# A change to a kernel

A Trainium2 kernel in raw Bass. Each change is traced through the code before it is run; then its result is given, and at the end why.

## The inputs

From the reference program:

~~~python
D_MODEL = 1024
BATCH = 1
SEQ = 256
DEPTH = 2
CHUNK = 64
Q_BLOCK = 128
EPS = 1e-6
POOL_WIDTH = D_MODEL // 4
POOL_WINDOWS = (2, 4, 8, 16)
POOL_GROUPS = len(POOL_WINDOWS)
POOL_GROUP_DIM = POOL_WIDTH // POOL_GROUPS
FOX_HEAD_DIM = 64
FOX_WIDTH = D_MODEL - POOL_WIDTH
FOX_HEADS = FOX_WIDTH // FOX_HEAD_DIM
SB_WIDTH = D_MODEL // 2
SB_HEAD_DIM = 64
SB_HEADS = SB_WIDTH // SB_HEAD_DIM
MLSTM_WIDTH = D_MODEL - SB_WIDTH
MLSTM_HEADS = 4
MLSTM_HEAD_DIM = MLSTM_WIDTH // MLSTM_HEADS
CONV_WIDTH = 4
D_FF = 7 * D_MODEL // 2
N_EXPERTS = 8
TOP_K = 2
EXPERT_ROWS = 128
EVEN_IN = POOL_WIDTH + 3 * FOX_WIDTH + FOX_HEADS
ODD_IN = 3 * SB_WIDTH + 4 * MLSTM_WIDTH + 2 * MLSTM_HEADS
kernel_name = 'hybrid_pool_fox_stickbreak_mlstm_moe_trunk'
F32 = jnp.float32
_drawn_inputs = setup_inputs
def setup_inputs(seed: int = 0) -> dict:
    key = jax.random.key(seed)
    ks = jax.random.split(key, 24)
    n_even = (DEPTH + 1) // 2
    n_odd = DEPTH // 2
    def dense(k, shape, fan_in):
        return jax.random.normal(k, shape, F32) * fan_in ** -0.5
    def gain(k, shape):
        return 1.0 + 0.1 * jax.random.normal(k, shape, F32)
    return {
        'x': jax.random.normal(ks[0], (BATCH, SEQ, D_MODEL), F32),
        'norm_mix_g': gain(ks[1], (DEPTH, D_MODEL)),
        'norm_ffn_g': gain(ks[2], (DEPTH, D_MODEL)),
        'norm_final_g': gain(ks[3], (D_MODEL,)),
        'ev_w_in': dense(ks[4], (n_even, D_MODEL, EVEN_IN), D_MODEL),
        'ev_b_forget': jax.random.uniform(ks[5], (n_even, FOX_HEADS), F32, 1.0, 6.0),
        'ev_pool_w': dense(ks[6], (n_even, POOL_GROUPS, POOL_GROUP_DIM, POOL_GROUP_DIM), POOL_GROUP_DIM),
        'ev_pool_scale': gain(ks[7], (n_even, POOL_WIDTH)),
        'ev_w_out': dense(ks[8], (n_even, D_MODEL, D_MODEL), D_MODEL),
        'ffn_w_gate': dense(ks[9], (n_even, D_MODEL, D_FF), D_MODEL),
        'ffn_w_up': dense(ks[10], (n_even, D_MODEL, D_FF), D_MODEL),
        'ffn_w_down': dense(ks[11], (n_even, D_FF, D_MODEL), D_FF),
        'od_w_in': dense(ks[12], (n_odd, D_MODEL, ODD_IN), D_MODEL),
        'od_b_igate': 0.1 * jax.random.normal(ks[13], (n_odd, MLSTM_HEADS), F32),
        'od_b_fgate': jax.random.uniform(ks[14], (n_odd, MLSTM_HEADS), F32, 3.0, 6.0),
        'od_conv_w': dense(ks[15], (n_odd, CONV_WIDTH, 2 * MLSTM_WIDTH), CONV_WIDTH),
        'od_head_norm_g': gain(ks[16], (n_odd, MLSTM_HEADS, MLSTM_HEAD_DIM)),
        'od_w_out': dense(ks[17], (n_odd, D_MODEL, D_MODEL), D_MODEL),
        'moe_w_router': dense(ks[18], (n_odd, D_MODEL, N_EXPERTS), D_MODEL),
        'moe_w_gate': dense(ks[19], (n_odd, N_EXPERTS, D_MODEL, D_FF), D_MODEL),
        'moe_w_up': dense(ks[20], (n_odd, N_EXPERTS, D_MODEL, D_FF), D_MODEL),
        'moe_w_down': dense(ks[21], (n_odd, N_EXPERTS, D_FF, D_MODEL), D_FF),
    }
def setup_inputs(seed=0):
    import zlib
    import numpy as np
    out = dict(_drawn_inputs(seed))
    spreads = {}
    factors = {'od_b_igate': 200.0}
    for name, (base, spread) in spreads.items():
        noise = np.random.default_rng([zlib.crc32(name.encode()), seed]).standard_normal(out[name].shape)
        drawn = base * np.exp(spread * noise) if base else spread * noise
        out[name] = __import__('jax').numpy.asarray(drawn.astype(out[name].dtype))
    for name, factor in factors.items():
        out[name] = (out[name] * factor).astype(out[name].dtype)
    return out
~~~

## The kernel

This version passes the check below. Parts that the changes do not touch are left out, as marked.

~~~python
from contextlib import ExitStack
import numpy as np
import concourse.bass as bass
from concourse import mybir
F32 = mybir.dt.float32
F32R = mybir.dt.float32r
I32 = mybir.dt.int32
ALU = mybir.AluOpType
ACT = mybir.ActivationFunctionType
AX = mybir.AxisListType.X
P = 128
SEQ = 256
T = SEQ // P
DM = 1024
DK = DM // P
# ... lines 16 to 18 left out
HD = 64
# ... lines 20 to 36 left out
SPLITS = 3
# ... lines 38 to 40 left out
WO_PIECES = 4
FFN_PIECES = 6 * NCH
N_WO0 = EVEN_PIECES
N_FFN = N_WO0 + WO_PIECES
# ... lines 45 to 94 left out
    ti, to = np.meshgrid(np.arange(SEQ), np.arange(SEQ), indexing="ij")
# ... lines 96 to 106 left out
    def fill(self, name, bank, signals=1):
        self.count[bank] += 1
        self.signals[bank] += signals
        self.uses[name] = (bank, self.count[bank], self.signals[bank])
# ... lines 111 to 144 left out
FFN_ORDER = []
for _c in range(NCH + 1):
    if _c < NCH:
        FFN_ORDER += [("g", _c, 0), ("u", _c, 0), ("g", _c, 1), ("u", _c, 1)]
    if _c:
        FFN_ORDER += [("d", _c - 1, 0), ("d", _c - 1, 1)]
def ends_a_fill(key):
# ... lines 152 to 158 stand in the diff
EXPERT_PIECES = len(EXPERT_ORDER)
assert EXPERT_PIECES == 2 * FULLS
def piece_size(key):
    kind, part, _ = key
    return PIECE if kind == "d" else PARTS[part][1]
def ends_a_product(key):
    kind, part, k = key
    if kind == "d":
# ... lines 167 to 183 left out
    before = (turn - 1) % TURNS
# ... lines 185 to 187 left out
DN = DM // NQ
# ... lines 189 to 193 left out
def plan_banks():
    banks = Banks()
# ... lines 196 to 216 left out
            if n == POOL_AT:
                banks.fill(("pool", g2), 4 + g2)
            if n == POOL_AT + 1:
                banks.fill(("poolmix", g2), 4 + g2)
    for t in range(T):
        for nh in range(2):
            banks.fill(("wout", 0, 2 * t + nh), 6 - 2 * t + nh)
# ... lines 224 to 230 stand in the diff
    banks.fill("mgate_rows", 5)
    banks.fill("mgate", 4)
    for n in range(len(ODD_JOBS)):
        banks.fill(("odd", n), 6 + n % 2)
        if n == ODD_SUMS_AFTER:
            banks.fill("mcum", 2)
        if n in ODD_ROWS_AFTER:
# ... lines 238 to 269 left out
    before = list(banks.count), list(banks.signals)
# ... lines 271 to 282 left out
def build_trunk(nc, x_d, w, cst_d, out_d):
    uses, bank_fills_per_item, bank_signals_per_item = plan_banks()
    with ExitStack() as ctx:
        def sb(name, shape, dt=F32):
            return ctx.enter_context(nc.sbuf_tensor(name, shape, dt))
        def sem(name):
            return ctx.enter_context(nc.semaphore(name))
# ... lines 290 to 299 left out
        def ps(use):
            return bank[uses[use][0]][:, :]
        def filled(use, item=0):
            b, _, n = uses[use]
            return s_filled[b], n + item * bank_signals_per_item[b]
        def drained(use, item=0):
            b, n, _ = uses[use]
            return s_drained[b], n + item * bank_fills_per_item[b]
        def fill_sem(use):
            return s_filled[uses[use][0]]
        def drain_sem(use):
            return s_drained[uses[use][0]]
        def open_bank(pe, use, item=0):
            b, n, _ = uses[use]
            if n > 1:
                pe.wait_ge(s_drained[b], n - 1 + item * bank_fills_per_item[b])
        raw = sb("raw", [P, RAW, PIECE])
        ring_at = nc.sbuf_base - RAW * PIECE * 4
        high = sb("high", [P, SPLITS, PIECE], F32R)
        low = sb("low", [P, SPLITS, PIECE], F32R)
        mix_h = sb("mix_h", [P, DK, SEQ], F32R)
        mix_h_at = nc.sbuf_base - DK * SEQ * 4
        mix_l = sb("mix_l", [P, DK, SEQ], F32R)
        assert nc.sbuf_base == ring_at + RING * 4
# ... lines 324 to 332 stand in the diff
        vec = sb("vec", [P, V_ALL])
        few_rows = sb("few_rows", [16, SEQ])
        w_small = sb("w_small", [P, DK, S_ALL])
        ws_h = sb("ws_h", [P, DK, S_ALL], F32R)
        ws_l = sb("ws_l", [P, DK, S_ALL], F32R)
        b_fgate = sb("b_fgate", [P, FOX_H])
        b_mgate = sb("b_mgate", [P, 2 * ML_H])
        ssq = sb("ssq", [P, 5, T, 2])
        inv_ms = sb("inv_ms", [P, 5, T])
        rstd = sb("rstd", [P, 5, T])
        unread = sb("unread", [P, T])
        route_i = sb("route_i", [1, 16], I32)
        s_cols = sb("s_cols", [P, S_COLS])
        arena = sb("arena", [P, ARENA])
        arena_at = nc.sbuf_base - ARENA * 4
        f_act_h = nc.alloc_sbuf_tensor_at("f_act_h", [P, 8, SEQ], F32R, offset=arena_at)
        f_act_l = nc.alloc_sbuf_tensor_at("f_act_l", [P, 8, SEQ], F32R, offset=arena_at + 8 * SEQ * 4)
        sel_all = nc.alloc_sbuf_tensor_at("sel_all", [P, T, NE * SLOTS], F32R,
                                          offset=arena_at + (NE + 1) * DK * SLOTS * 4)
        expert_rows = nc.alloc_sbuf_tensor_at("expert_rows", [P, 2 * DK * SEQ], F32, offset=ht_at)
        hn_h = ht_h[:, :, :].rearrange("p (t k) c -> p t (k c)", t=T)
        hn_l = ht_l[:, :, :].rearrange("p (t k) c -> p t (k c)", t=T)
        mq_in = nc.alloc_sbuf_tensor_at("mq_in", [P, 4, SEQ], F32, offset=mix_h_at + 4 * SEQ * 4)
        taken = [0, 0]
        def view(region, at, *shape):
            size = int(np.prod(shape))
            v = region[:, at:at + size]
            if len(shape) == 2:
                return v.rearrange("p (a b) -> p a b", a=shape[0])
            if len(shape) == 3:
# ... lines 363 to 375 left out
        frow = nc.alloc_sbuf_tensor_at("frow", [P, 384], F32R, offset=frow_at)
        fsel = nc.alloc_sbuf_tensor_at("fsel", [P, FOX_H], F32R, offset=frow_at + 4 * 384)
        fmask = nc.alloc_sbuf_tensor_at("fmask", [P, 384], F32R, offset=frow_at + 4 * (384 + 16))
        ident_r = nc.alloc_sbuf_tensor_at("ident_r", [P, P], F32R, offset=frow_at + 4 * (2 * 384 + 16))
        assert frow_at + 4 * (2 * 384 + 16 + P) <= arena_at + 4 * ARENA
        _, f_silu, f_v = layout(arena, (16, SEQ), (2, SEQ), (2, SEQ))
# ... lines 382 to 391 left out
        sgt = nc.alloc_sbuf_tensor_at("sgt", [P, NG, SEQ], F32R, offset=arena_at + 4 * (
# ... lines 393 to 431 left out
        fact_ready = sem("fact_ready")
# ... lines 433 to 444 left out
        hn_ready = sem("hn_ready")
        dve_step = sem("dve_step")
        act_step = sem("act_step")
        fu_ready = sem("fu_ready")
        fln_ready = sem("fln_ready")
        flf_ready = sem("flf_ready")
        frow_high = sem("frow_high")
# ... lines 452 to 458 stand in the diff
        mv_ones = sem("mv_ones")
        conv_ready = sem("conv_ready")
        conv_silu = sem("conv_silu")
        mr_ready = sem("mr_ready")
        mem_ready = sem("mem_ready")
        sbl_ready = sem("sbl_ready")
        sbsp_ready = sem("sbsp_ready")
# ... lines 466 to 486 left out
        def piece(buf, n, rows):
            return buf[:, raw_slot(n) if buf is raw else n % SPLITS, :].rearrange("p (k f) -> p k f", k=rows)
# ... lines 489 to 510 left out
        def product(key):
            kind, part, _ = key
# ... lines 513 to 525 left out
        def make_high(act, n):
            act.wait_ge(*raw_landed(n))
            if n == 0:
                for i in range(2):
                    nc.scalar.activation(first_halves(high)[i], first_halves(raw)[i], ACT.Copy).then_inc(high_ready, 1)
                return
            if n >= SPLITS:
                act.wait_ge(*used(n - SPLITS))
            nc.scalar.activation(high[:, n % SPLITS, :], raw[:, raw_slot(n), :], ACT.Copy).then_inc(high_ready, 1)
# ... lines 535 to 538 left out
        def first_high(act, i):
            act.wait_ge(*raw_landed(0))
            nc.scalar.activation(first_halves(high)[i], first_halves(raw)[i], ACT.Copy).then_inc(high_ready, 1)
# ... lines 542 to 556 left out
        def job_target(job):
# ... lines 558 to 560 left out
            cols = slice(idx * SEQ, (idx + 1) * SEQ)
# ... lines 562 to 577 left out
        def _(sp):
# ... lines 579 to 594 left out
            def expert_piece(wt, j):
                kind, part, k = EXPERT_ORDER[j]
# ... lines 597 to 658 left out
            for t in range(T):
                for half in range(2):
                    cols = slice(half * 512, half * 512 + 512)
# ... lines 662 to 665 left out
        def _(pe):
# ... lines 667 to 680 left out
            def mm3(out, l_high, l_low, r_high, r_low, start, stop):
                mm(out, l_high, r_high, start=start, stop=False)
                mm(out, l_high, r_low, start=False, stop=False)
                return mm(out, l_low, r_high, start=False, stop=stop)
            def project(stage, n, jobs, base):
# ... lines 686 to 689 left out
                wh, wl = piece(high, base + n, DK), piece(low, base + n, DK)
# ... lines 691 to 703 left out
                last.then_inc(fill_sem(use), 1)
            def small_projection(use, col, width, j):
# ... lines 706 to 713 left out
                last.then_inc(fill_sem(rows), 1)
            def small_columns(use, width):
# ... lines 716 to 720 left out
                last.then_inc(fill_sem(use), 1)
            def prefix_sums(use, src, width):
# ... lines 723 to 725 left out
                mm(ps(use)[:, width:2 * width], u_inc, src[:, 1, :], start=False,
                   stop=True).then_inc(fill_sem(use), 1)
            def output_piece(layer, base, j, tiles=(0, 1)):
                output_quarters(layer, base, j, range(2 * tiles[0], 2 * tiles[-1] + 2))
            def output_quarters(layer, base, j, quarters):
                pe.wait_ge(*split_done(base + j))
                wh, wl = piece(high, base + j, 2), piece(low, base + j, 2)
                for n in quarters:
                    t, cols = n // 2, slice(n % 2 * 512, n % 2 * 512 + 512)
# ... lines 735 to 741 left out
                    if j == WO_PIECES - 1:
                        last.then_inc(fill_sem(use), 1)
# ... lines 744 to 747 left out
            def pool_windows(g2):
                use = ("pool", g2)
                open_bank(pe, use)
                for g in range(2):
                    grp = 2 * g2 + g
                    o = ps(use)[g * HD:(g + 1) * HD, :]
                    cols = slice(grp * HD, (grp + 1) * HD)
# ... lines 755 to 757 left out
                last.then_inc(fill_sem(use), 1)
            def pool_mix(g2):
                use = ("poolmix", g2)
                open_bank(pe, use)
                mm(ps(use)[:, 0:SEQ], pool_w[:, g2, :], pooled[:, g2, :], start=True, stop=True).then_inc(
                    fill_sem(use), 1)
            def pair_values(use, h, v, weights):
                open_bank(pe, use)
                outs = [ps(use)[i * HD:(i + 1) * HD, 0:SEQ] for i in range(2)]
                cols = [slice((h + i) * HD, (h + i + 1) * HD) for i in range(2)]
                for i in range(2):
                    mm(outs[i], v[:, 0, cols[i]], weights[i][:, 0:SEQ], start=True, stop=False)
                for i in range(2):
                    mm(outs[i][:, P:SEQ], v[:, 1, cols[i]], weights[i][:, SEQ:384], start=False, stop=True).then_inc(
                        fill_sem(use), 1)
            def head_rows(h):
                return slice((h % 2) * HD, (h % 2 + 1) * HD)
            def forget_rows():
                open_bank(pe, "frows")
                mm(ps("frows")[:, 0:SEQ], fnlf[:, 0, :], u_inc_ones, start=True, stop=False)
                mm(ps("frows")[:, P:SEQ], fnlf[:, 1, :], u_inc, start=False, stop=True).then_inc(fill_sem("frows"), 1)
            def fox_scores(h):
# ... lines 780 to 797 left out
                for a in pair:
                    rows = head_rows(a)
                    mm(ps(("fox_s", a))[:, P:384], fq[rows, a // 2, P:SEQ], fk[rows, a // 2, :], start=False,
                       stop=True).then_inc(fill_sem(("fox_s", a)), 1)
            def fox_turn(h):
# ... lines 803 to 807 left out
                last.then_inc(fill_sem(use), 1)
# ... lines 809 to 816 left out
            for n in range(EVEN_STEPS):
# ... lines 818 to 822 left out
                if n == 1:
                    pe.wait_ge(vec_loaded, 16 * 4)
                    open_bank(pe, "vectors")
                    nc.tensor.transpose(ps("vectors")[:, 0:V_ALL], vec_rows[:, :], ident[0:V_ALL, 0:V_ALL]).then_inc(
                        fill_sem("vectors"), 1)
# ... lines 828 to 846 left out
                    pe.wait_ge(*drained(("even", POOL_JOB)))
                    for g2 in range(2):
                        pool_windows(g2)
                if n == POOL_AT + 1:
                    for g2 in range(2):
                        pe.wait_ge(*drained(("pool", g2)))
                        pool_mix(g2)
            for t in range(T):
# ... lines 855 to 874 stand in the diff
                pe.wait_ge(fact_ready, 4 * c + 2 * h + 2)
                for q in quarters:
                    t, cols = q // 2, slice(q % 2 * 512, q % 2 * 512 + 512)
                    if c == 0 and h == 0:
                        open_bank(pe, ("fdown", q))
                    for k in range(2):
                        a = (c % 2) * 4 + 2 * h + k
                        last = mm3(ps(("fdown", q)), f_act_h[:, a, t * P:(t + 1) * P], f_act_l[:, a, t * P:(t + 1) * P],
                                   wh[:, k, cols], wl[:, k, cols], c == 0 and h == 0 and k == 0,
                                   c == NCH - 1 and h == 1 and k == 1)
                    if c == NCH - 1 and h == 1:
                        last.then_inc(fill_sem(("fdown", q)), 1)
                return last
            for j, key in enumerate(FFN_ORDER[:-2]):
                kind, c, h = key
                pe.wait_ge(*split_done(N_FFN + j))
                last = ffn_down(N_FFN + j, c, h) if kind == "d" else ffn_gate_up(N_FFN + j, kind, c, h)
                if key in FFN_COUNTED:
                    last.then_inc(ffn_piece_used, 1)
            for t in range(T):
                for j in range(FFN_PIECES - 2, FFN_PIECES):
                    pe.wait_ge(*split_done(N_FFN + j))
                    last = ffn_down(N_FFN + j, *FFN_ORDER[j][1:], range(2 * t, 2 * t + 2))
# ... lines 898 to 901 left out
            def gate_rows(h):
                use = ("mrow", h)
                open_bank(pe, use)
# ... lines 905 to 910 left out
                last.then_inc(fill_sem(use), 1)
            def rows_to_columns():
                open_bank(pe, "mr")
# ... lines 914 to 918 left out
                last.then_inc(fill_sem("mr"), 1)
            def stick_scores(g):
# ... lines 921 to 928 left out
                for a in pair:
                    rows = head_rows(a)
                    mm(ps(("sb_z", a))[:, SEQ:384], sk[rows, a // 2, P:SEQ], sq[rows, a // 2, P:SEQ], start=True,
                       stop=True).then_inc(fill_sem(("sb_z", a)), 1)
            def stick_later(a):
# ... lines 934 to 939 left out
                mm(ps(use)[:, SEQ:384], l_str, sp_h[:, SEQ:384], start=True, stop=True).then_inc(fill_sem(use), 1)
# ... lines 941 to 945 left out
            def ml_scores(h):
# ... lines 947 to 951 left out
                mm(ps(use)[:, SEQ:384], mqk[:, 4 + h, P:SEQ], mqk[:, h, P:SEQ], start=True, stop=True).then_inc(
                    fill_sem(use), 1)
            def ml_values(h):
# ... lines 955 to 964 left out
                mm(o[:, 1, :], wt[:, SEQ:384], mv[:, ML_H + h, :], start=False, stop=True).then_inc(fill_sem(use), 1)
# ... lines 966 to 994 left out
            for h in range(ML_H):
# ... lines 996 to 1000 left out
                last.then_inc(fill_sem(use), 1)
# ... lines 1002 to 1008 left out
            def turned_rows(t):
                for half in range(2):
# ... lines 1011 to 1016 left out
                    last.then_inc(fill_sem(use), 1)
            def partial_logits(t):
                use = ("rparts", t)
                open_bank(pe, use)
                for half in range(2):
                    pe.wait_ge(*drained(("xt", t, half)))
                    for q in range(NQ):
# ... lines 1024 to 1026 left out
                        if half:
                            ins.then_inc(fill_sem(use), 1)
# ... lines 1029 to 1038 left out
            last.then_inc(fill_sem("router"), 1)
# ... lines 1040 to 1050 left out
            def expert_gate_up(j, item):
                key = EXPERT_ORDER[j]
                kind, part, k = key
# ... lines 1054 to 1097 left out
            def gather(half, k):
# ... lines 1099 to 1111 left out
                last.then_inc(fill_sem(use), 1)
            def combine(item):
# ... lines 1114 to 1117 left out
                for t in range(T):
                    for r in range(NG):
                        for part in (y_h, y_l):
                            first, final = r == 0 and part is y_h, r == NG - 1 and part is y_l
                            for q in range(NQ):
# ... lines 1123 to 1128 left out
                                if t == T - 1 and final:
                                    last.then_inc(fill_sem(use), 1)
            def expert_item(item, first=False):
                for j, key in enumerate(EXPERT_ORDER):
                    kind, part, k = key
# ... lines 1134 to 1186 left out
        def _(act):
# ... lines 1188 to 1192 left out
            def mix_high_part(chunk, use, scale=1.0):
                act.wait_ge(*filled(use))
                fn(mix_h[:, chunk, :], ps(use)[:, 0:SEQ], ACT.Copy, scale=scale).then_inc(mix_high, 1)
            def squares(j, added=None):
                if added is not None:
                    fn(unread[:, :], inv_ms[:, j - 1, :], ACT.Sqrt)
                for t in range(T):
                    if j == 0:
                        fn(hn[:, t, :], x[:, t, :], ACT.Square, accum_out=ssq[:, j, t, 0:1]).then_inc(ssq_ready, 1)
                    else:
                        for half in range(2):
# ... lines 1204 to 1207 left out
                            cols = slice(half * 512, half * 512 + 512)
# ... lines 1209 to 1212 left out
            def norm_banks(j, first=0, last=4):
                for i in range(first, last):
                    act.wait_ge(*filled(("norm", j, i)))
                    fn(ht_h[:, 2 * i:2 * i + 2, :], ps(("norm", j, i)).rearrange("p (k c) -> p k c", k=2),
                       ACT.Copy).then_inc(ht_high, 1)
# ... lines 1218 to 1230 left out
            fn(ws_h[:, :, :], w_small[:, :, :], ACT.Copy).then_inc(ws_high, 1)
            def fox_exp(h):
# ... lines 1233 to 1235 left out
                fn(fp[:, h % 4, P:384], ps(use)[:, P:384], ACT.Exp, bias=fmax[:, h, 1:2],
                   accum_out=fsum[:, h, 1:2]).then_inc(drain_sem(use), 1)
            def fox_turned(h):
                use = ("fox_pt", h)
                act.wait_ge(*filled(use))
                fn(fpt[:, h % 4, :], ps(use)[:, 0:384], ACT.Copy).then_inc(drain_sem(use), 1)
            for n in range(EVEN_STEPS):
# ... lines 1243 to 1249 left out
                if n % 2 and n < len(EVEN_JOBS):
                    act.wait_ge(*filled(("even", n)))
                    dst, scale, shape = job_target(EVEN_JOBS[n])
                    fn(dst, shape(ps(("even", n))), ACT.Copy, scale=scale).then_inc(drain_sem(("even", n)), 1)
                if n == EVEN_STEPS - 2:
                    fox_turned(FOX_TURNS[n] + 1)
                high_parts(n + SPLITS)
                if n == EVEN_SUMS_AFTER:
                    act.wait_ge(*filled("frows"))
                    fn(frow[:, 0:P], ps("frows")[:, 0:P], ACT.Copy)
                    fn(frow[:, P:384], ps("frows")[:, 0:SEQ], ACT.Copy).then_inc(frow_high, 1)
                    act.wait_ge(cst_loaded, 16)
                    fn(ident_r[:, :], ident, ACT.Copy)
                    fn(fmask[:, 0:P], cst[:, C_CM + P:C_CM + 2 * P], ACT.Copy)
                    fn(fmask[:, P:384], cst[:, C_CM:C_CM + 2 * P], ACT.Copy).then_inc(fmask_ready, 1)
                if n in FOX_TURNS and n < EVEN_STEPS - 2:
                    fox_turned(FOX_TURNS[n] + 1)
                if n in FOX_SCORES:
                    for i in range(2):
                        fox_exp(FOX_SCORES[n] + i)
# ... lines 1270 to 1291 stand in the diff
                        act_high_pair(c, h)
            high_parts(N_ODD)
            squares(2, ("fdown",))
            norm_banks(2)
            high_parts(N_ODD + 1, 2)
            log_of_1_plus_exp(me, mu_ready, 1, mln_ready)
            def stick_logs(g):
                for a in (g, g + 1):
# ... lines 1300 to 1319 left out
            for n in range(len(ODD_JOBS)):
                if n not in DVE_ODD_JOBS:
                    act.wait_ge(*filled(("odd", n)))
                    dst, scale, shape = job_target(ODD_JOBS[n])
                    func = ACT.Sigmoid if ODD_JOBS[n][1] == "mo" else ACT.Copy
                    fn(dst, shape(ps(("odd", n))), func, scale=scale).then_inc(drain_sem(("odd", n)), 1)
# ... lines 1326 to 1329 left out
                high_parts(N_ODD + n + SPLITS)
                if n in SB_LATER:
                    stick_weights(SB_LATER[n])
                if n == SILU_AT:
                    act.wait_ge(conv_ready, 8)
                    for half in range(2):
                        v = mqk[:, 4 * half:4 * half + 4, :]
                        fn(v, v, ACT.Silu).then_inc(conv_silu, 1)
# ... lines 1338 to 1353 left out
            def squares_of_router(t, half):
                act.wait_ge(*drained(("wout", 1, 2 * t + half)))
                cols = slice(half * 512, half * 512 + 512)
                fn(hn[:, t, cols], x[:, t, cols], ACT.Square, accum_out=ssq[:, 3, t, half:half + 1]).then_inc(
                    ssq_ready, 1)
            def scaled_high(t, cols):
                fn(hn_h[:, t, cols], x[:, t, cols], ACT.Copy, scale=rstd[:, 3, t:t + 1]).then_inc(hn_high, 1)
# ... lines 1361 to 1371 left out
            fn(xt[:, 0, 0:4, :].rearrange("p k c -> p (k c)"), ps(("xt", 0, 0)), ACT.Copy).then_inc(
                drain_sem(("xt", 0, 0)), 1)
            squares_of_router(1, 1)
            for t in range(T):
                act.wait_ge(*filled(("rparts", t)))
                fn(xt_parts[:, t, :], ps(("rparts", t))[:, 0:P], ACT.Copy).then_inc(drain_sem(("rparts", t)), 1)
# ... lines 1378 to 1383 left out
            def gathered_rows(half, k):
                use = ("gather", half, k)
                act.wait_ge(*filled(use))
                fn(xg_all[:, half * FIRST_ITEMS:(half + 1) * FIRST_ITEMS, k, :],
                   ps(use)[:, 0:GATHERED].rearrange("p (i s) -> p i s", i=FIRST_ITEMS), ACT.Copy,
                   scale=vec[:, V_GAIN + k:V_GAIN + k + 1]).then_inc(drain_sem(use), 1)
            def gate_silu(part, item):
                for r in range(NG):
# ... lines 1392 to 1395 left out
                    fn(m_silu[:, r, 0:WIDTHS[part]], ps(use)[:, 0:WIDTHS[part]], ACT.Silu).then_inc(drain_sem(use), 1)
            def expert_item(item, first=False):
# ... lines 1398 to 1401 left out
                for half in range(2):
# ... lines 1403 to 1405 left out
                    fn(sgt[:, 2 * half:2 * half + rows, :],
                       ps(use)[:, 0:rows * SEQ].rearrange("p (r c) -> p r c", r=rows), ACT.Copy).then_inc(
                           drain_sem(use), 1)
                gate_silu(1, item)
                for r in DOWN_ORDER:
                    use = ("md", r)
                    act.wait_ge(*filled(use, item))
                    fn(y_h[:, r, :], ps(use)[:, 0:DN], ACT.Copy).then_inc(y_high, 1)
# ... lines 1414 to 1426 left out
        def _(pool):
# ... lines 1428 to 1450 left out
            def mask_diagonals(v, mask, s):
                blocks = v.rearrange("p (b c) -> p b c", b=3)[:, 0:3:2, :]
                nc.gpsimd.tensor_tensor(blocks, blocks, mask[:, None, :].to_broadcast([P, 2, P]),
                                        ALU.mult).then_inc(s, 1)
# ... lines 1455 to 1470 left out
        def _(dve):
# ... lines 1472 to 1483 left out
            def norm_rows(j, t):
                norm_factor(j, t)
                dve.wait_ge(g_loaded, 16 * (j + 1))
                for half in range(2):
                    cols = slice(half * 512, half * 512 + 512)
                    V.scalar_tensor_tensor(hn[:, t, cols], x[:, t, cols], rstd[:, j, t:t + 1], g_row[:, cols], ALU.mult,
                                           ALU.mult).then_inc(hn_ready, 1)
            def norm_banks(j, first=0, last=4):
                for i in range(first, last):
                    dve.wait_ge(ht_high, 4 * j + i + 1)
                    V.tensor_tensor(ht_l[:, 2 * i:2 * i + 2, :], ps(("norm", j, i)).rearrange("p (k c) -> p k c", k=2),
                                    ht_h[:, 2 * i:2 * i + 2, :].bitcast(F32), ALU.subtract).then_inc(
                                        drain_sem(("norm", j, i)), 1)
            def copy_rows(use, width):
                rows = use + "_rows"
                dve.wait_ge(*filled(rows))
                V.tensor_copy(few_rows[0:width, :], ps(rows)[0:width, 0:SEQ]).then_inc(drain_sem(rows), 1)
            def low_parts(first, count=1):
                for n in range(first, first + count):
                    make_low(dve, n)
            def mix_low_part(chunk, use, number, scale=1.0):
                if number:
                    dve.wait_ge(mix_high, number)
                V.scalar_tensor_tensor(mix_l[:, chunk, :], ps(use)[:, 0:SEQ], scale, mix_h[:, chunk, :].bitcast(F32),
                                       ALU.mult, ALU.subtract).then_inc(drain_sem(use), 1)
            def drain_job(stage, jobs, n):
                dve.wait_ge(*filled((stage, n)))
                dst, scale, shape = job_target(jobs[n])
                V.tensor_scalar(dst, shape(ps((stage, n))), scale, None, ALU.mult).then_inc(
                    drain_sem((stage, n)), 1)
            def add_and_norm(j, added):
                for t in range(T):
                    for nh in range(2):
# ... lines 1517 to 1519 left out
                        V.tensor_tensor(quarter, quarter, ps(use), ALU.add).then_inc(drain_sem(use), 1)
# ... lines 1521 to 1524 left out
            def scale_router():
                dve.wait_ge(gate_w_loaded, 48)
                steps.done(V.memset(w_router, 0.0))
                V.tensor_tensor(w_router[:, :, 0:NE], w_small[:, :, S_R:S_R + NE],
                                vec[:, V_GAIN:V_GAIN + DK, None].to_broadcast([P, DK, NE]), ALU.mult).then_inc(
# ... lines 1530 to 1542 left out
            def forget_gates():
                dve.wait_ge(bias_loaded, 48)
                dve.wait_ge(*filled("fgate"))
                V.tensor_tensor(fu, ps("fgate")[:, 0:T * FOX_H].rearrange("p (t h) -> p t h", t=T),
                                row_bias(b_fgate, FOX_H), ALU.add).then_inc(drain_sem("fgate"), 1)
                dve.wait_ge(*drained("fgate"))
                V.scalar_tensor_tensor(fe, fu, -1.0, fu, ALU.mult, ALU.min).then_inc(fu_ready, 1)
# ... lines 1550 to 1554 left out
                V.tensor_scalar(fnlf.rearrange("p t (q i) -> p t q i", q=NQ)[:, :, :, 0:FOX_H],
                                flf[:, :, None, :].to_broadcast([P, T, NQ, FOX_H]), -1.0, None, ALU.mult).then_inc(
# ... lines 1557 to 1562 left out
            def fox_scaled(h):
# ... lines 1564 to 1567 left out
                V.tensor_scalar(buf[:, P:384], buf[:, P:384], finv[:, h, 1:2], None, ALU.mult).then_inc(fprob_ready, 1)
            for n in range(EVEN_STEPS):
# ... lines 1570 to 1577 left out
                if n == 1:
                    dve.wait_ge(*filled("vectors"))
                    V.tensor_copy(vec[:, :], ps("vectors")[:, 0:V_ALL]).then_inc(drain_sem("vectors"), 1)
# ... lines 1581 to 1587 left out
                for g2 in range(2):
                    if n == POOL_AT:
                        dve.wait_ge(*filled(("pool", g2)))
                        V.tensor_copy(pooled[:, g2, :], ps(("pool", g2))[:, 0:SEQ]).then_inc(
                            drain_sem(("pool", g2)), 1)
                low_parts(n + SPLITS)
                if n == EVEN_SUMS_AFTER:
                    dve.wait_ge(frow_high, 1)
                    for p0 in (GRP, 3 * GRP):
                        rows = slice(p0, p0 + GRP)
                        for cols, src in ((slice(0, P), slice(0, P)), (slice(P, 384), slice(0, SEQ))):
                            last = V.tensor_tensor(frow[rows, cols], ps("frows")[rows, src],
                                                   frow[rows, cols].bitcast(F32), ALU.subtract)
                    last.then_inc(drain_sem("frows"), 1)
                for g2 in range(2):
                    if n == POOL_AT + 1:
                        dve.wait_ge(*filled(("poolmix", g2)))
                        scale = vec[:, V_POOL + g2:V_POOL + g2 + 1]
                        steps.done(V.tensor_scalar(mix_h[:, g2, :], ps(("poolmix", g2))[:, 0:SEQ], scale, None,
                                                   ALU.mult))
# ... lines 1608 to 1621 stand in the diff
                    dve.wait_ge(fact_high, 4 * c + j + 1)
# ... lines 1623 to 1632 stand in the diff
            low_parts(N_ODD)
            add_and_norm(2, ("fdown",))
            copy_rows("mgate", 2 * ML_H)
            low_parts(N_ODD + 1, 2)
            dve.wait_ge(*filled("mgate"))
            V.tensor_tensor(mu, ps("mgate")[:, 0:T * 2 * ML_H].rearrange("p (t h) -> p t h", t=T),
                            row_bias(b_mgate, 2 * ML_H), ALU.add).then_inc(drain_sem("mgate"), 1)
            dve.wait_ge(*drained("mgate"))
            V.scalar_tensor_tensor(me, mu[:, :, ML_H:], -1.0, mu[:, :, ML_H:], ALU.mult, ALU.min).then_inc(mu_ready, 1)
            dve.wait_ge(mln_ready, 1)
            V.scalar_tensor_tensor(ml_lf, mu[:, :, ML_H:], 0.0, me, ALU.min, ALU.subtract).then_inc(mlf_ready, 1)
            def gate_columns():
                dve.wait_ge(*filled("mcum"))
                V.tensor_copy(m_rn_f, ps("mcum")[:, 0:T * ML_H].rearrange("p (t h) -> p t h", t=T)).then_inc(
                    drain_sem("mcum"), 1)
                dve.wait_ge(*drained("mcum"))
                steps.done(V.tensor_tensor(m_an, mu[:, :, 0:ML_H], m_rn_f, ALU.subtract))
            def gate_rows(h):
# ... lines 1651 to 1653 left out
                V.tensor_tensor(ml_f[:, 1, :], ps(use)[:, SEQ:2 * SEQ], ml_f[:, 0, :], ALU.subtract).then_inc(
                    drain_sem(use), 1)
# ... lines 1656 to 1658 left out
                V.scalar_tensor_tensor(ml_r[:, h, :], ml_r[:, h, :], -1.0, ml_f[:, 0, :], ALU.mult,
                                       ALU.min).then_inc(mr_ready, 1)
                dve.wait_ge(mr_ready, h + 1)
            def conv_chunk(k):
# ... lines 1663 to 1666 left out
                n = steps.mark(V.tensor_scalar(dst, src, tap(TAPS - 1), None, ALU.mult))
                for d in range(1, TAPS):
                    steps.wait(n)
                    ins = V.scalar_tensor_tensor(dst[:, d:], src[:, 0:SEQ - d], tap(TAPS - 1 - d), dst[:, d:],
                                                 ALU.mult, ALU.add)
# ... lines 1672 to 1675 left out
            def stick_parts(g):
                for a in (g, g + 1):
# ... lines 1678 to 1680 left out
                    V.scalar_tensor_tensor(sb_sp[:, a % 3, :], z, 0.0, sb_l[:, a % 2, :], ALU.max,
                                           ALU.add).then_inc(sbsp_ready, 1)
                    V.scalar_tensor_tensor(sb_w[:, a % 4, :], z, 0.0, sb_l[:, a % 2, :], ALU.min,
                                           ALU.subtract).then_inc(drain_sem(use), 1)
            def stick_later(g):
                for a in (g, g + 1):
# ... lines 1687 to 1690 left out
                    V.tensor_tensor(buf, buf, ps(use)[:, 0:384], ALU.subtract).then_inc(drain_sem(use), 1)
# ... lines 1692 to 1695 left out
            def ml_weighted(h):
# ... lines 1697 to 1699 left out
                V.scalar_tensor_tensor(ml_w[:, h % 4, :], ml_e[h], P ** -0.5, ps(use)[:, 0:384], ALU.mult,
                                       ALU.mult).then_inc(drain_sem(use), 1)
            def ml_divided(g):
# ... lines 1703 to 1713 left out
                last.then_inc(drain_sem(use), 1)
            for n in range(len(ODD_JOBS)):
# ... lines 1716 to 1733 left out
                if n == ROWS_TURNED_AT:
                    dve.wait_ge(*filled("mr"))
                    V.tensor_tensor(m_em, ps("mr")[:, 0:T * ML_H].rearrange("p (t h) -> p t h", t=T), m_rn_f,
                                    ALU.subtract).then_inc(drain_sem("mr"), 1)
# ... lines 1738 to 1755 left out
            for t in range(T):
# ... lines 1757 to 1759 left out
                V.tensor_tensor(ml_h[:, t, :], ml_h[:, t, :], ml_o[:, t, :], ALU.mult).then_inc(md_ready, 1)
# ... lines 1761 to 1783 left out
            def add_output(t, nh):
# ... lines 1785 to 1787 left out
                V.tensor_tensor(quarter, quarter, ps(use), ALU.add).then_inc(drain_sem(use), 1)
            def turned_part(t, half):
                use = ("xt", t, half)
                dve.wait_ge(*filled(use))
                V.tensor_copy(xt[:, t, 4 * half:4 * half + 4, :].rearrange("p k c -> p (k c)"), ps(use)).then_inc(
                    drain_sem(use), 1)
            def scaled_low(t, cols, n):
                dve.wait_ge(hn_high, n)
                V.scalar_tensor_tensor(hn_l[:, t, cols], x[:, t, cols], rstd[:, 3, t:t + 1],
                                       hn_h[:, t, cols].bitcast(F32), ALU.mult, ALU.subtract).then_inc(hn_split, 1)
# ... lines 1798 to 1885 left out
            for t in range(T):
                for half in range(2):
                    cols = slice(half * 512, half * 512 + 512)
# ... lines 1889 to 1911 left out
            def gated_rows(item, q, t):
                cols = x[:, t, q * DN:(q + 1) * DN]
# ... lines 1914 to 1954 left out
            def final_rows(t):
                norm_factor(4, t)
                for half in range(2):
                    cols = slice(half * 512, half * 512 + 512)
# ... lines 1959 to 1984 left out
~~~

## The check

Each version is built for the chip and then run in the instruction-level simulator with its race detector on. The run must end, and the outputs must be finite and agree with the reference within bounds. A version can fail by a data race, a semaphore race, a deadlock, NaN or inf, wrong values, a read of memory that it has not written, or a refusal by the build. The simulator fills memory that was never written with NaN and refuses most reads of bytes that still belong to an earlier tile. The race detector takes semaphore waits and drains, with what follows from them, as order. Queue order serves between TensorE's matmuls and transposes, except in the row-tile case below; on another engine it does not order a compute instruction's write after an earlier compute instruction's read, whatever the distance. It also counts as data races, when nothing orders them, two engines on one PSUM bank and 32-partition quadrant, reads included; two matmuls from different row tiles of one tiling mode into one bank and quadrant; and two Pool instructions in which different Q7 cores both read or both write the same 16 partitions, the cores being counted from each operand's start partition. A wait on an engine's compute instruction covers its earlier compute instructions. Most reads of SBUF or PSUM bytes last written under another tensor's name are refused, padding included.

## Change 1, to the kernel above

~~~diff
--- before.py
+++ after.py
@@ -152,7 +152,7 @@
     kind, c, h = key
     if kind == "d":
         return ("fdown", 3) if (c, h) == (NCH - 1, 1) else None
-    return ("gu", c, 2 * h + 1) if kind == "u" else None
+    return kind, c, 2 * h + 1
 FFN_COUNTED = [k for k in FFN_ORDER if ends_a_fill(k) is None]
 EXPERT_ORDER = [(kind, part, k) for part in range(len(PARTS)) for kind in "gu" for k in range(DK)]
 EXPERT_ORDER += [("d", part, m) for part in range(len(PARTS)) for m in range(DPAIRS[part])]
@@ -224,7 +224,8 @@
     norm(1)
     for c in range(NCH):
         for j in range(4):
-            banks.fill(("gu", c, j), j)
+            banks.fill(("g", c, j), j % 2)
+            banks.fill(("u", c, j), 2 + j % 2)
     for n in range(4):
         banks.fill(("fdown", n), 4 + n)
     norm(2)
@@ -324,9 +325,11 @@
         ring = nc.alloc_sbuf_tensor_at("ring", [P, RING], F32, offset=ring_at)
         x = sb("x", [P, T, DM])
         hn = sb("hn", [P, T, DM])
-        ht_h = sb("ht_h", [P, DK, SEQ], F32R)
-        ht_at = nc.sbuf_base - DK * SEQ * 4
-        ht_l = sb("ht_l", [P, DK, SEQ], F32R)
+        ht_both = sb("ht_both", [P, 2 * DK * SEQ], F32R)
+        ht_at = nc.sbuf_base - 2 * DK * SEQ * 4
+        ht_pairs = ht_both[:, :].rearrange("p (s k c) -> p s k c", s=2, k=DK)
+        ht_h = ht_pairs[:, 0, :, :]
+        ht_l = ht_pairs[:, 1, :, :]
         cst = sb("cst", [P, C_BAND])
         g_row = sb("g_row", [P, DM])
         vec_rows = sb("vec_rows", [V_ALL, P])
@@ -452,7 +455,9 @@
         fmax_ready = sem("fmax_ready")
         fmask_ready = sem("fmask_ready")
         fprob_ready = sem("fprob_ready")
+        fhalf_ready = sem("fhalf_ready")
         fsilu_ready = sem("fsilu_ready")
+        fgated_ready = sem("fgated_ready")
         mu_ready = sem("mu_ready")
         mln_ready = sem("mln_ready")
         mlf_ready = sem("mlf_ready")
@@ -855,20 +860,21 @@
                 output_half(WO_PIECES - 1, t)
             transposes_of_norm(1)
             def ffn_gate_up(n, kind, c, h):
-                g = 0 if kind == "g" else 1
                 wh, wl = piece(high, n, DK), piece(low, n, DK)
                 for j in (2 * h, 2 * h + 1):
-                    use = ("gu", c, j)
-                    if g == 0:
-                        open_bank(pe, use)
+                    use = (kind, c, j)
+                    open_bank(pe, use)
                     cols = slice((j % 2) * P, (j % 2 + 1) * P)
+                    both = ps(use).rearrange("p (s c) -> p s c", s=2)
                     for k in range(DK):
-                        if (g, c, j) == (0, 0, 0) and k % 2 == 0:
+                        if (kind, c, j) == ("g", 0, 0) and k % 2 == 0:
                             pe.wait_ge(*drained(("norm", 1, k // 2)))
-                        last = mm3(ps(use)[:, g * SEQ:(g + 1) * SEQ], wh[:, k, cols], wl[:, k, cols], ht_h[:, k, :],
-                                   ht_l[:, k, :], k == 0, k == DK - 1)
-                    if g:
-                        last.then_inc(fill_sem(use), 1)
+                        if k < DK - 1:
+                            mm(both, wh[:, k, cols], ht_pairs[:, :, k, :], start=k == 0, stop=False)
+                        mm(both[:, 0, :], wl[:, k, cols], ht_h[:, k, :], start=False, stop=False)
+                        if k == DK - 1:
+                            last = mm(both, wh[:, k, cols], ht_pairs[:, :, k, :], start=False, stop=True)
+                    last.then_inc(fill_sem(use), 1)
                 return last
             def ffn_down(n, c, h, quarters=range(4)):
                 wh, wl = piece(high, n, 2), piece(low, n, 2)
@@ -1270,22 +1276,29 @@
             squares(1, ("wout", 0))
             norm_banks(1)
             high_parts(N_FFN + 2)
+            def second_halves(kind, c, h):
+                for j in (2 * h, 2 * h + 1):
+                    use = (kind, c, j)
+                    act.wait_ge(*filled(use))
+                    if (c, h) != (0, 0):
+                        act.wait_ge(fgated_ready if kind == "g" else fact_ready, 4 * c + j - 1)
+                    fn((f_silu if kind == "g" else f_v)[:, j % 2, :], ps(use)[:, SEQ:2 * SEQ],
+                       ACT.Copy).then_inc(fhalf_ready, 1)
             def silu_pair(c, h):
                 for j in (2 * h, 2 * h + 1):
-                    act.wait_ge(*filled(("gu", c, j)))
-                    if (c, h) != (0, 0):
-                        b = (c, j - 2) if h else (c - 1, j + 2)
-                        act.wait_ge(*drained(("gu",) + b))
-                    fn(f_silu[:, j % 2, :], ps(("gu", c, j))[:, 0:SEQ], ACT.Silu).then_inc(fsilu_ready, 1)
+                    act.wait_ge(*drained(("g", c, j)))
+                    fn(f_silu[:, j % 2, :], f_silu[:, j % 2, :], ACT.Silu).then_inc(fsilu_ready, 1)
             def act_high_pair(c, h):
                 for j in (2 * h, 2 * h + 1):
-                    act.wait_ge(*drained(("gu", c, j)))
+                    act.wait_ge(fgated_ready, 4 * c + j + 1)
                     fn(f_act_h[:, (c % 2) * 4 + j, :], f_v[:, j % 2, :], ACT.Copy).then_inc(fact_high, 1)
             for j, (kind, c, h) in enumerate(FFN_ORDER):
                 if j >= SPLITS:
+                    kind, c, h = FFN_ORDER[j - SPLITS]
+                    if kind != "d":
+                        second_halves(kind, c, h)
                     high_parts(N_FFN + j)
-                    kind, c, h = FFN_ORDER[j - SPLITS]
-                    if kind == "u":
+                    if kind == "g":
                         silu_pair(c, h)
                     kind, c, h = FFN_ORDER[j - SPLITS - 1] if j > SPLITS else ("", 0, 0)
                     if kind == "u":
@@ -1608,14 +1621,23 @@
                         mix_low_part(g2, ("poolmix", g2), 0, scale)
             add_and_norm(1, ("wout", 0))
             low_parts(N_FFN + 2)
+            def gate_sums(c, h):
+                for j in (2 * h, 2 * h + 1):
+                    use = ("g", c, j)
+                    dve.wait_ge(fhalf_ready, 8 * c + 4 * h + j % 2 + 1)
+                    V.tensor_tensor(f_silu[:, j % 2, :], f_silu[:, j % 2, :], ps(use)[:, 0:SEQ],
+                                    ALU.add).then_inc(drain_sem(use), 1)
             def gated_pair(c, h):
                 for j in (2 * h, 2 * h + 1):
-                    use = ("gu", c, j)
+                    use = ("u", c, j)
+                    dve.wait_ge(fhalf_ready, 8 * c + 4 * h + 2 + j % 2 + 1)
+                    V.tensor_tensor(f_v[:, j % 2, :], f_v[:, j % 2, :], ps(use)[:, 0:SEQ],
+                                    ALU.add).then_inc(drain_sem(use), 1)
+                for j in (2 * h, 2 * h + 1):
                     dve.wait_ge(fsilu_ready, 4 * c + j + 1)
-                    if (c, h) != (0, 0):
-                        dve.wait_ge(fact_ready, 4 * c + j - 1)
-                    V.tensor_tensor(f_v[:, j % 2, :], f_silu[:, j % 2, :], ps(use)[:, SEQ:2 * SEQ],
-                                    ALU.mult).then_inc(drain_sem(use), 1)
+                    dve.wait_ge(*drained(("u", c, j)))
+                    V.tensor_tensor(f_v[:, j % 2, :], f_v[:, j % 2, :], f_silu[:, j % 2, :],
+                                    ALU.mult).then_inc(fgated_ready, 1)
             def act_low_pair(c, h):
                 for j in (2 * h, 2 * h + 1):
                     a = (c % 2) * 4 + j
@@ -1623,10 +1645,12 @@
                     V.tensor_tensor(f_act_l[:, a, :], f_v[:, j % 2, :], f_act_h[:, a, :].bitcast(F32),
                                     ALU.subtract).then_inc(fact_ready, 1)
             for j in range(SPLITS, FFN_PIECES):
-                low_parts(N_FFN + j)
                 kind, c, h = FFN_ORDER[j - SPLITS]
+                if kind == "g":
+                    gate_sums(c, h)
                 if kind == "u":
                     gated_pair(c, h)
+                low_parts(N_FFN + j)
                 kind, c, h = FFN_ORDER[j - SPLITS - 1] if j > SPLITS else ("", 0, 0)
                 if kind == "u":
                     act_low_pair(c, h)
~~~

### Trace

1. Hunks in order.
- `ends_a_fill`: "g" and "u" pieces return `(kind, c, 2h+1)`; "g" leaves `FFN_COUNTED`.
- `plan_banks`: "g" fills go to bank `j % 2`, "u" fills to bank `2 + j % 2`.
- `ht_h` and `ht_l` become the halves of one tensor `ht_both`; new view `ht_pairs`.
- New semaphores `fhalf_ready`, `fgated_ready`.
- `ffn_gate_up`: two matmuls per k, one 512 wide over `ht_pairs[:, :, k, :]`; each use opens and signals its own bank.
- ScalarE: new `second_halves`, `silu_pair` in place on `f_silu`, `act_high_pair` waits on `fgated_ready`, loop reordered.
- VectorE: new `gate_sums`, `gated_pair` rewritten, `low_parts` moved after them.

2. `ht_both`. It takes 2·8·256·4 = 16384 bytes, the sum of the two old tensors, and `ht_at` is its start. The half `ht_h` is contiguous, so `"p (t k) c -> p t (k c)"` still merges k and c. Both `norm_banks` functions now write under the name `ht_both`, which is the name the matmuls read. `expert_rows` keeps the same bytes.

3. Matmul shape. `both` is [128, 2, 256] = 512 fp32, one bank. The moving pattern steps 2048 elements between halves, inside the 4096-element row. At k=0 the `start=True` matmul writes all 512 columns, so later ones accumulate. Columns 0:256 hold wh·hh + wl·hh and columns 256:512 hold wh·hl; their sum is the three terms of `mm3`. At k=7 the 512-wide matmul comes last and carries the increment. The Trainium skill, "TensorE: Matmul & The Clock Gate", states that matmuls complete in program order, so that signal covers the group. The wait on `drained(("norm", 1, k // 2))` precedes the first read of `ht_l[:, k]`.

4. `used` of pieces. Its body is left out. By `ends_a_fill`, piece ("g", c, h) maps to use ("g", c, 2h+1), which exists in `uses` and is signalled on the piece's last matmul. "g" pieces no longer reach `ffn_piece_used`, so no instruction carries two increments.

5. `fhalf_ready` counts. ScalarE runs `second_halves` in the order g(c,0), u(c,0), g(c,1), u(c,1), two increments each, eight per c. g(0,0) gives 1, 2; u(0,0) gives 3, 4; g(0,1) 5, 6; u(0,1) 7, 8; g(1,0) 9, 10. `gate_sums` waits `8c + 4h + j%2 + 1`: 1, 2, then 5, 6, then 9, 10. `gated_pair` waits 3, 4, then 7, 8. They match. `fsilu_ready` and `fgated_ready` both count 4c+j+1 in the same order.

6. PSUM readers. ScalarE copies columns 256:512 after `filled(use)`. VectorE reads columns 0:256 only after `fhalf_ready` from that copy, and then signals the drain, so `open_bank` covers both readers. Each add has one PSUM input, which is legal.

7. `f_silu[:, j%2]`. The chain is copy (ScalarE), add (VectorE, after `fhalf_ready`), Silu (after `drained(("g", c, j))`), multiply (after `fsilu_ready`). The next copy, at (0,1), j=2, waits `fgated_ready >= 1`, the multiply of j=0; at (1,0), j=0, it waits 3, the multiply of (0, j=2). That multiply follows the Silu, so the reuse is closed.

8. `f_v[:, j%2]`. The chain is copy, add, multiply (after `drained(("u", c, j))`, its own engine's add), high copy (after `fgated_ready` 4c+j+1), low subtract (after `fact_high`). The next copy waits `fact_ready >= 4c+j-1`, the subtract two steps back, which follows ScalarE's own read through `fact_high`. The removed `fact_ready` wait of VectorE has moved here.

9. First writes at (0,0). ScalarE now writes `f_v` first, with only `filled(("u",0,0))`. That fill follows `drained(("norm",1,·))`, which follows the output projection and the attention behind it. Which earlier arena view shares those bytes is in lines left out.

10. Deadlock? The order is G00, U00, G01, U01, G10, U10, G11, U11, D00, D01, G20, U20, G21, U21, D10, D11 (pieces 0–15). With s = j−3, ScalarE at trip j does halves(s), high(j), silu(s) if g, and high pair(s−1) if u. VectorE does sums(s) or gated(s), low(j), and low pair(s−1).
- j=3: halves G00, high(3) after used(0), Silu after VectorE's sums, which stand first in its trip.
- j=4: halves U00; VectorE gated U00, `fgated_ready` 2.
- j=5: halves G01 waits `fgated_ready` 1, 2 from VectorE trip 4. TensorE's G01 needs drained G00 (trip 3) and split(2). Then high pair U00, and VectorE low pair gives `fact_ready` 2.
- j=6: halves U01 waits `fact_ready` 1, 2 from VectorE trip 5. TensorE's U01 needs drained U00 (trip 4) and split(3).
- D00 is s=8 and needs `fact_ready` 2, long met. D10 (s=14) needs 6, from U10 (s=5).
- G20 (s=10, j=13) waits `fgated_ready` 7, 8 from U11 (trip 10); U20 waits `fact_ready` 7, 8 from trip 11.
Every wait points to an earlier trip or to an earlier position in the same trip.

11. Last trips. `FFN_PIECES` = 6·NCH = N. The list ends G(L,1) at N−6, U(L,1) at N−5, D(L−1,·) at N−4 and N−3, D(L,·) at N−2 and N−1, with L = NCH−1. The last trip j=N−1 has s=N−4 and s−1=N−5. So U(L,1) is copied and gated at j=N−2, and its high and low pairs run at j=N−1. `fact_ready` reaches 4·NCH, which D(L,1) needs as 4L+4.

12. `f_act_h` reuse. The high pair (c,h) overwrites slot (c%2)·4+j, read by D(c−2,h). For c=2, h=0 the reader D00 is piece 8 and U20 is piece 11. The write waits `fgated_ready`, which follows the add, `fhalf_ready` and `filled(("u",2,j))`, a matmul later than D00 on TensorE. For h=1, D01 (9) precedes U21 (13). `f_act_l` follows through `fact_high`.

13. Banks after the loop. `norm(2)` and later fills take their counts from `banks.fill`. Each new fill has exactly one fill signal and one drain signal, so the thresholds stay consistent. Each bank's semaphore increments arrive in fill order, since `open_bank` waits for n−1 drains.

14. float32r at 512 columns already occurs in `ffn_down` on a contiguous slice. For a two-level moving pattern of this dtype with a matching two-level PSUM output, the Trainium skill does not say more than the 512 limit, which is met. The body of `mm` is left out.

15. Weighing. No unordered pair, count mismatch or cycle shows in the printed lines. The riskiest new access is ScalarE's copy into `f_v[:, j % 2, :]` over earlier readers, closed by `act.wait_ge(... fact_ready, 4 * c + j - 1)`. Residual risk lies in the builder's treatment of the paired moving operand and in the unprinted `used`. The version is expected to pass.

Verdict before the run: it passes the check (chance of passing: 82 in 100).

### Result

The version passed the check. It also gave the right result on a Trainium2 chip.

## Why change 1 passed

A near version read memory that it had not written, or went out of bounds:

~~~text
RuntimeError: Attempt to read data for sbuf tensor ht_both_53 (id: 36) accessed memory that's potentially conflicting with
  - ht_h (line 288, 
~~~

From that version to this one:

~~~diff
--- before.py
+++ after.py
@@ -326,7 +326,9 @@
         x = sb("x", [P, T, DM])
         hn = sb("hn", [P, T, DM])
-        ht_h = sb("ht_h", [P, DK, SEQ], F32R)
-        ht_at = nc.sbuf_base - DK * SEQ * 4
-        ht_l = sb("ht_l", [P, DK, SEQ], F32R)
+        ht_both = sb("ht_both", [P, 2 * DK * SEQ], F32R)
+        ht_at = nc.sbuf_base - 2 * DK * SEQ * 4
+        ht_pairs = ht_both[:, :].rearrange("p (s k c) -> p s k c", s=2, k=DK)
+        ht_h = ht_pairs[:, 0, :, :]
+        ht_l = ht_pairs[:, 1, :, :]
         cst = sb("cst", [P, C_BAND])
         g_row = sb("g_row", [P, DM])
@@ -351,6 +353,4 @@
         sel_all = nc.alloc_sbuf_tensor_at("sel_all", [P, T, NE * SLOTS], F32R,
                                           offset=arena_at + (NE + 1) * DK * SLOTS * 4)
-        ht_both = nc.alloc_sbuf_tensor_at("ht_both", [P, 2 * DK * SEQ], F32R, offset=ht_at)
-        ht_pairs = ht_both[:, :].rearrange("p (s k c) -> p s k c", s=2, k=DK)
         expert_rows = nc.alloc_sbuf_tensor_at("expert_rows", [P, 2 * DK * SEQ], F32, offset=ht_at)
         hn_h = ht_h[:, :, :].rearrange("p (t k) c -> p t (k c)", t=T)
~~~

The most fragile place was the 512-wide matmul `mm(both, wh[:, k, cols], ht_pairs[:, :, k, :], start=k == 0, stop=False)`, which needs one operand spanning the high and the low half. The rule comes from the check's description: most reads of SBUF bytes last written under another tensor's name are refused.

The near version kept `ht_h` and `ht_l` as separate tensors and laid `ht_both` over them with `nc.alloc_sbuf_tensor_at("ht_both", [P, 2 * DK * SEQ], F32R, offset=ht_at)`. The `norm_banks` functions wrote under `ht_h` and `ht_l`, while `ht_pairs` read under `ht_both`. The message names this pair: a read of `ht_both_53` conflicting with `ht_h`. It does not name the instruction, which is likely the k=0 matmul of ("g", 0, 0).

This version allocates `ht_both = sb("ht_both", [P, 2 * DK * SEQ], F32R)` and cuts `ht_h = ht_pairs[:, 0, :, :]` and `ht_l = ht_pairs[:, 1, :, :]` from it, so writer and reader share one name over the same 16384 bytes. Order comes from `pe.wait_ge(*drained(("norm", 1, k // 2)))`: that drain is signalled by the `ht_l` subtract, which follows `ht_high`. The near version on a chip: not run.

The trace in hindsight. Step 2 decided it: both `norm_banks` functions write under `ht_both`, the name the matmuls read. Step 3 noted the wait, already in the kernel, that orders the first read. Step 4 rested on the left-out body of `used`, step 9 on the left-out arena views, and step 14 on the left-out body of `mm`. The pass settles these for the simulator: the build accepts the two-level float32r moving operand, the "g" pieces resolve through their fill signal, and the first copies into `f_silu` and `f_v` race with no earlier arena user. The chip run shows that the paired operand gives the right values.

To carry over. When a change reads two SBUF tensors through one wider operand, check that the writers use views cut from the same allocated tensor as the reader; a matmul's read through an `alloc_sbuf_tensor_at` alias over separately named tensors is refused by this check while the bytes it reads were last written under those other names.
